# A change to a kernel

A Trainium2 kernel in raw Bass. Each change is traced through the code before it is run; then its result is given, and at the end why.

## The inputs

From the reference program:

~~~python
D_MODEL = 1024
BATCH = 1
SEQ = 256
DEPTH = 1
N_META = 16
RET_HEADS = 8
RET_QK_DIM = 128
RET_V_DIM = 128
RET_CHUNK = 128
ROPE_BASE = 10000.0
LRU_WIDTH = D_MODEL
LRU_BLOCKS = 4
LRU_BLOCK = LRU_WIDTH // LRU_BLOCKS
CONV_WIDTH = 4
LRU_C = 8.0
FFN_HIDDEN = ((8 * D_MODEL // 3 + 255) // 256) * 256
RET_QK = RET_HEADS * RET_QK_DIM
RET_V = RET_HEADS * RET_V_DIM
IN_COLS = 2 * RET_QK + 2 * RET_V + 2 * LRU_WIDTH + 2 * D_MODEL
NORM_EPS = 1e-6
CHUNK = 64
D_MIX = D_MODEL
D_MLSTM = D_MIX // 2
N_MLSTM_HEADS = 4
DH_MLSTM = D_MLSTM // N_MLSTM_HEADS
CONV_W = 4
D_GMLP = D_MIX - D_MLSTM
N_GMLP_GROUPS = 8
DG_GMLP = D_GMLP // N_GMLP_GROUPS
GMLP_BLOCK = 128
D_IN = 4 * D_MLSTM + 2 * N_MLSTM_HEADS + 2 * D_GMLP
N_EXPERT_GROUPS = 4
EXPERTS_PER_GROUP = 8
N_EXPERTS = N_EXPERT_GROUPS * EXPERTS_PER_GROUP
TOP_K = 2
D_FF_EXPERT = 512
MOE_BLOCK = 128
EPS = 1e-6
_drawn_inputs = setup_inputs
def setup_inputs(seed=0):
    out = dict(first_inputs(seed))
    for name, value in second_inputs(seed + 1).items():
        if name != "x":
            out[name + "_2"] = value
    return out
def setup_inputs(seed=0):
    import zlib
    import numpy as np
    out = dict(_drawn_inputs(seed))
    spreads = {}
    factors = {'lru_ba': 64.0,
     'lru_bx': 44.841,
     'b_igate_2': 64.0,
     'g_mlstm_out_2': 12.014,
     'g_gmlp_v_2': 49.28,
     'b_spatial_2': 64.0,
     'g_gmlp_out_2': 11.611,
     'b_router_group_2': 48.812,
     'b_router_expert_2': 24.703,
     'final_g_2': 8.382,
     'ffn_norm_w': 2.741,
     'norm2_g_2': 7.123}
    for name, (base, spread) in spreads.items():
        noise = np.random.default_rng([zlib.crc32(name.encode()), seed]).standard_normal(out[name].shape)
        drawn = base * np.exp(spread * noise) if base else spread * noise
        out[name] = __import__('jax').numpy.asarray(drawn.astype(out[name].dtype))
    for name, factor in factors.items():
        out[name] = (out[name] * factor).astype(out[name].dtype)
    return out
~~~

## The kernel

This version passes the check below. Parts that the changes do not touch are left out, as marked.

~~~python
from contextlib import ExitStack
import numpy as np
import concourse.bass as bass
from concourse import mybir
F32 = mybir.dt.float32
F32R = mybir.dt.float32r
ALU = mybir.AluOpType
ACT = mybir.ActivationFunctionType
AX = mybir.AxisListType
P = 128
D = 1024
KT = D // P
T = 256
# ... lines 14 to 17 left out
NE = 32
# ... lines 19 to 21 left out
NS = 3
CAP = 64
NFIX = 4
# ... lines 25 to 67 left out
class Tally:
    def __init__(self, sem):
        self.sem, self.n = sem, 0
# ... lines 71 to 118 left out
def build(nc, io, out):
    with ExitStack() as ctx:
        def sb(name, shape, dt=F32):
            return ctx.enter_context(nc.sbuf_tensor(name, shape, dt))
        def sem(name):
            return ctx.enter_context(nc.semaphore(name))
        ring = sb("ring", [P, NS, 4096])
        R = sb("R", [P, NREG, RSZ])
        xm = R[0:NM, 3, 0:1024]
        rot = sb("rot", [P, 3, 128])
        st = sb("st", [P, 4, 512])
        par = sb("par", [P, 168])
        ident = sb("ident", [P, P])
        desc = R[:, 0, 2048:2112]
        wif = R[:, 0, 2112:2176].rearrange("p (k n) -> p k n", k=KT)
        wr = sb("wr", [P, KT, 36])
        rb = sb("rb", [P, 36])
        bif = sb("bif", [4, 2])
        sml = R[:, 5, 2048:2176]
        psum = [ctx.enter_context(nc.psum_tensor(f"pb{i}", [P, 512], F32)) for i in range(8)]
        with ExitStack() as cut:
            def sbr(name, shape):
                return cut.enter_context(nc.sbuf_tensor(name, shape, F32R))
            wh, wl = sbr("wh", [P, NW, 1024]), sbr("wl", [P, NW, 1024])
            ah, al = sbr("ah", [P, KT, TT]), sbr("al", [P, KT, TT])
            bh, bl = sbr("bh", [P, KT, T]), sbr("bl", [P, KT, T])
        ext = sb("ext", [P, 14592])
        tmpb = sb("tmpb", [P, 2, 512])
        wh8, wl8 = sb("wh8", [P, KT, 8], F32R), sb("wl8", [P, KT, 8], F32R)
        den = sb("den", [P, 8])
        c1 = sb("c1", [P, 16])
        eid = sb("eid", [1, 40], mybir.dt.int32)
        live = sb("live", [1, 40], mybir.dt.int32)
        flag = sb("flag", [P, 1], mybir.dt.int32)
        def reg(i, cols=None, n=None):
            v = R[:, i, :]
            return v[:, 0:cols].rearrange("p (a b) -> p a b", a=n) if n else v
        def flat(v):
            return v.rearrange("p a b -> p (a b)")
        X = reg(0, 2048, 2)
        prow = [R[:, 9, 0:128], R[:, 9, 128:256]]
        w_lru = R[:, 6:8, :].rearrange("p a b -> p (a b)")[:, 0:4096].rearrange("p (a g k n) -> p a g k n", a=2, g=4, k=2)
        XS = reg(2, 2048, 2)
# ... lines 162 to 177 left out
        wsp = R[:, 1, 1024:2048].rearrange("p (g s) -> p g s", g=8)
        sq = reg(1)[:, 1024:2048].rearrange("p (a b) -> p a b", a=2)
        QK, qkT, cqT = reg(3, 2048, 2), R[:, 4, 0:8 * 259].rearrange("p (a b) -> p a b", a=8), reg(5, 2048, 8)
        VE = R[:, 6, 0:2 * 4 * 132].rearrange("p (t h d) -> p t h d", t=2, h=4)
        SO, UG = reg(7, 1024, 2), R[:, 7, 1024:2048].rearrange("p (a b) -> p a b", a=2)
        VG = reg(1, 1024, 2)
        gif = sml[:, 112:128].rearrange("p (t c) -> p t c", t=2)
        acol = sml[:, 64:80].rearrange("p (t x h) -> p t x h", t=2, x=2)
# ... lines 186 to 191 stand in the diff
            (0, 128), (128, 256), (256, 288), (288, 320), (320, 352), (352, 384), (384, 896)))
        def rows(j):
            v = R[0:4, 9, 1024:2048] if j < 4 else R[0:4, 6, 1056:2080]
            return v.rearrange("p (j t) -> p j t", j=4)[:, j % 4, :]
        def gates2(i):
            return tmpb[:, i - 1, :]
        def prods(i):
            return st[:, i - 1, :]
# ... lines 200 to 211 left out
        g2rows = par[:, P + n_page2 + KT:P + n_page2 + 2 * KT]
# ... lines 213 to 216 left out
        s_desc, s_x, s_par, s_lru, s_c, s_dec = (sem(n) for n in ("d_desc", "d_x", "d_par", "d_lru", "d_c", "d_dec"))
        s_spa, s_c2, s_c3, s_out = (sem(n) for n in ("d_spa", "d_c2", "d_c3", "d_out"))
        s_ring = [sem(f"d_ring{i}") for i in range(NS + 4)]
        s_part, s_parT, s_lpad, s_spl, s_spa_ = (sem(n) for n in ("par_turned", "par_columns", "lru_pad", "splus", "splus_act"))
        s_sq, s_nv, s_np, s_xs, s_nt, s_nh, s_nl = (sem(n) for n in (
            "squares", "mean", "rstd", "x_scaled", "x_turned", "x_hi", "x_lo"))
        s_hi, s_lo, s_mm = sem("w_hi"), sem("w_lo"), sem("w_products")
        s_ea, s_ev = sem("out_by_act"), sem("out_by_dve")
        s_lt, s_lruT, s_conv, s_gm, s_gate = (sem(n) for n in ("lin_turned", "lruT", "conv", "gate_products", "gates"))
        s_sa, s_sc, s_sqr = sem("scan_act"), sem("scan_dve"), sem("scan_sqrt")
        s_rot, s_rt, s_qk = sem("rotated"), sem("rot_turned"), sem("qkT")
        s_hs, s_hd, s_ho, s_hc = (sem(n) for n in ("head_scores", "head_decayed", "head_out", "head_copied"))
        s_zt, s_zm, s_zh, s_zl = (sem(n) for n in ("z_turned", "z_product", "z_hi", "z_lo"))
        s_on, s_op, s_og = sem("o_mean"), sem("o_rstd"), sem("o_gated")
        s_gt, s_gh, s_gl = sem("go_turned"), sem("go_hi"), sem("go_lo")
# ... lines 232 to 238 stand in the diff
        s_wt, s_ws = sem("ws_turned"), sem("ws_masked")
        s_ms, s_md, s_me, s_mo, s_my = (sem(n) for n in ("m_scores", "m_weights", "m_exp", "m_out", "m_scaled"))
        s_vs, s_vn, s_vp, s_sp, s_gy = (sem(n) for n in ("vg_squares", "vg_dve", "vg_rstd", "spatial", "gated"))
        s_y, s_yp, s_yt, s_yh, s_yl = (sem(n) for n in ("y_dve", "y_rstd", "y_turned", "y_hi", "y_lo"))
        s_one = sem("ones")
        s_lg, s_rt_d, s_rt_a, s_rk = sem("logits"), sem("route_dve"), sem("route_act"), sem("ranks")
        s_sel, s_gx, s_xga, s_xgd = sem("selected"), sem("gathered"), sem("gather_act"), sem("gather_dve")
# ... lines 246 to 251 stand in the diff
        assert N0 == len(PROJ)
        pieces, PIECES = [], []
        for i, (_, _, kn, _, n) in enumerate(chunks):
# ... lines 255 to 277 left out
            EV.append(n_out["D"])
        def pieces_of(name):
            return PIECES[NAMES.index(name)]
# ... lines 281 to 290 stand in the diff
            if s == NS + 2:
                return R[:, 1:5:3, 0:2048]
            if s == NS + 3:
                return R[:, 7:9, :].rearrange("p a b -> p (a b)")[:, 0:4096].rearrange("p (j n) -> p j n", j=2)
            return ext[:, (s - NS) * 4096:(s - NS + 1) * 4096].rearrange("p (j n) -> p j n", j=2)
# ... lines 296 to 313 left out
        def sync(e):
            e.dma_start(ident[:, :], io["ident"]).then_inc(s_x, 16)
            e.dma_start(xm, io["meta_tokens"]).then_inc(s_x, 16)
            for t in range(2):
                e.dma_start(X[:, t, :], io["x"][0, t * P:(t + 1) * P, :]).then_inc(s_x, 16)
            for name, page, at, n in cuts[1::2]:
                e.dma_start(prow[page][at:at + n, :], par_rows(name)).then_inc(s_par, 16)
            for i, (w, k0, kn, c0, n) in enumerate(chunks):
                if i >= NS:
                    e.wait_ge(s_lo, PIECES[i - NS][-1] + 1)
                src = w[k0 * P:(k0 + kn) * P, c0:c0 + n].rearrange("(k p) n -> p k n", p=P)
                e.dma_start(ring_view(i), src).then_inc(s_ring[i % NS], 16)
# ... lines 326 to 339 left out
            e.wait_ge(s_mm, ACC["o21"])
            fixed(5)
            fixed(6)
# ... lines 343 to 349 stand in the diff
                        continue
                    for j in range(2):
                        if m % 6 == 0:
                            if p == NFIX // 2 and j == 0:
                                e.wait_ge(s_eid, 4)
                            which[j] = e.value_load(eid[0:1, 2 * p + j:2 * p + j + 1], min_val=0, max_val=NE - 1)
                            used[j] = e.value_load(live[0:1, 2 * p + j:2 * p + j + 1], min_val=0, max_val=1)
                        v = w[bass.ds(which[j], 1)].rearrange("a (p k) n -> p (a k) n", k=per)[:, k0:k0 + kn, :]
                        e.dma_start(chunk_view(m)[:, j], v, cond=used[j] == 1, cond_hint=True).then_inc(s_ring[chunk_slot(m)], 16)
                for i in range(2):
                    e.wait_ge(s_ln, 3 + 4 * i + 1)
                    e.dma_start(out[0, i * P:(i + 1) * P, :], X[:, i, :]).then_inc(s_out, 16)
# ... lines 362 to 368 left out
        def gpsimd(e):
# ... lines 370 to 373 left out
            for i in range(3):
                m = SPAN[i][1]
                e.wait_ge(s_nv, i + 1)
                power(sml[0:m, i:i + 1], m).then_inc(s_np, 1)
# ... lines 378 to 393 left out
            e.dma_start(reg(7)[:, 0:H1 * TT], io["dec"]).then_inc(s_dec, 16)
            e.wait_ge(s_on, 1)
            power(sml[:, 48:64]).then_inc(s_op, 1)
            e.wait_ge(s_nv, 4)
            power(sml[:, 1:3]).then_inc(s_np, 1)
# ... lines 399 to 405 left out
            power(sml[:, 108:110]).then_inc(s_f1p, 1)
            e.wait_ge(s_f1, 6)
            power(sml[:, 1:3]).then_inc(s_f1p, 1)
# ... lines 409 to 413 left out
            power(yss).then_inc(s_yp, 1)
            e.wait_ge(s_y, N_YN)
            e.dma_start(tab, io["place"]).then_inc(s_c3, 16)
# ... lines 417 to 422 stand in the diff
                    power(sml[:, 110 + i:111 + i]).then_inc(s_lp, 1)
            e.wait_ge(s_rt_d, N_FLAG)
            over = e.value_load(flag[0:1, 0:1], min_val=0, max_val=1)
# ... lines 426 to 429 left out
        def tensor(e):
            def turn(o, i, n):
                return e.transpose(o, i, ident[0:n, 0:n])
# ... lines 433 to 479 left out
            turn(psum[6][:, 128:128 + n_page2], prow[1][0:n_page2, :], n_page2).then_inc(s_part, 1)
# ... lines 481 to 869 left out
            for k in range(KT):
                if k >= 4:
                    e.wait_ge(s_nl, 21 + k)
                for i in range(2):
                    t = e.matmul(psum[i][:, 0:36], xT[:, k, i * P:(i + 1) * P], wr[:, k, :], start=k == 0, stop=k == KT - 1)
            t.then_inc(s_lg, 1)
            CH = st[:, 0, :].rearrange("p (a i n) -> p a i n", a=8, i=2)[:, 6]
            e.wait_ge(s_rt_d, N_CH)
            e.wait_ge(s_c3, 32)
            e.matmul(psum[1][:, 0:32], U, CH[:, 0, :], start=True, stop=True)
            e.matmul(psum[1][:, 32:64], ONE, CH[:, 0, :], start=True, stop=False)
            e.matmul(psum[1][:, 32:64], U, CH[:, 1, :], start=False, stop=True)
# ... lines 882 to 925 stand in the diff
                    t.then_inc(s_ch, 1)
# ... lines 927 to 992 stand in the diff
                experts(PAIRS[0])
# ... lines 994 to 1007 stand in the diff
                return e.activation(square[0:m, 0:w], src, ACT.Square, accum_out=dst)
            state = [0]
            def hi():
# ... lines 1011 to 1019 left out
                e.activation(cut_view(wh, c), ring_view(i)[:, k:k + kn, :], Copy).then_inc(s_hi, 1)
            def two(g, dst, b, sem_in, sem_out):
                e.wait_ge(sem_in, g % 4 + 1)
                e.activation(dst, psum[b][:, :].rearrange("p (a b) -> p a b", a=2), Copy).then_inc(sem_out, 1)
            def norm_hi():
                for k in range(KT):
                    e.wait_ge(s_nt, k + 1)
                    e.activation(ah[:, k, :], psum[k][:, 0:TT], Copy, scale=pc("mix_norm_w", k)).then_inc(s_nh, 1)
            def x_hi(r, j0, b, dst, scale):
                e.wait_ge(s_nt, 8 * r + j0 + 2)
                for k in (j0, j0 + 1):
                    e.activation(dst[:, k, :], psum[b][:, (k - j0) * T:(k - j0 + 1) * T], Copy,
                                 scale=pc(scale, k)).then_inc(s_nh, 1)
# ... lines 1033 to 1036 left out
            for i in range(3):
# ... lines 1038 to 1040 left out
                total(xm if i == 0 else X[:, i - 1, :], sml[0:m, i:i + 1], m).then_inc(s_sq, 1)
# ... lines 1042 to 1044 left out
            e.activation(tmp8, tmp8, ACT.Exp, scale=-1.0).then_inc(s_spa_, 1)
            e.wait_ge(s_spl, 3)
            e.activation(tmp8, tmp8, ACT.Ln).then_inc(s_spa_, 1)
            def lin_copy(c):
                for k in range(4 * c, 4 * c + 4):
                    e.wait_ge(s_lt, k + 1)
                    e.activation(lruT[:, k, 3:275], psum[6 + k % 2][:, 0:TT], Copy).then_inc(s_lruT, 1)
# ... lines 1052 to 1055 left out
            def lin_out(c):
                e.wait_ge(s_mm, ACC[f"lru{c}", 1])
                e.activation(lin[:, 0, c * 512:(c + 1) * 512], psum[1 + 3 * c][:, :], Copy).then_inc(s_ea, 1)
            def v_out(c):
                for x, i in enumerate((1, 2, 0)):
# ... lines 1061 to 1063 left out
                    e.activation(o, psum[3 * c + x][0:m, :], Copy).then_inc(s_ea, 1)
            def rot_copy(n):
# ... lines 1066 to 1071 left out
                e.activation(dst[:, 4 * c:4 * c + 4, a0:a0 + m],
                             psum[6 + n % 2][:, 0:4 * m].rearrange("p (h t) -> p h t", h=4), Copy).then_inc(s_qk, 1)
            def head_out(h):
# ... lines 1075 to 1083 left out
                e.activation(O[:, :, h * P:(h + 1) * P], psum[b][:, 0:2 * P].rearrange("p (a b) -> p a b", a=2),
                             Copy).then_inc(s_hc, 1)
            def gate_out(name, dst, c, func, scaled=False):
                b = PROJ[NAMES.index(name)][2]
                for i in (1, 2):
                    e.wait_ge(s_mm, ACC[name, i])
                    e.activation(dst[:, i - 1, c * 512:(c + 1) * 512], psum[b[i - 1]][:, :], func,
                                 scale=sml[:, i:i + 1] if scaled else 1.0).then_inc(s_ea, 1)
# ... lines 1092 to 1231 left out
            for j in range(7):
                n = 512 if j < 5 else 256
                if j < 6:
# ... lines 1235 to 1243 left out
                    for i in (1, 2):
# ... lines 1245 to 1247 left out
                        e.activation(gates2(i)[:, 0:n], psum[i - 1][:, 0:n], ACT.Silu, scale=sml[:, i:i + 1]).then_inc(s_ea, 1)
# ... lines 1249 to 1259 left out
            for i in range(2):
# ... lines 1261 to 1264 left out
                total(X[:, i, :], sml[:, 108 + i:109 + i]).then_inc(s_f1a, 1)
            e.wait_ge(s_c, 144)
            e.activation(wh8[:, :, :], wif, Copy).then_inc(s_w8h, 1)
            for c in range(2):
                for q in range(4):
                    hi()
                    if c == 0 and q == 1:
                        for i in range(2):
                            e.wait_ge(s_f1, i + 1)
                            e.wait_ge(s_f1a, 2 + i)
                            total(XS[:, i, :], sml[:, 1 + i:2 + i]).then_inc(s_f1a, 1)
# ... lines 1276 to 1278 left out
                e.activation(QK[:, 0, c * 512:(c + 1) * 512], psum[3 * c][:, :], Copy, scale=sml[:, 1:2]).then_inc(s_ea, 1)
# ... lines 1280 to 1287 left out
            e.activation(rows(2), rows(2), ACT.Exp, scale=-1.0).then_inc(s_ra, 1)
# ... lines 1289 to 1294 left out
            e.activation(rows(0), rows(0), ACT.Exp, scale=-1.0).then_inc(s_ra, 1)
# ... lines 1296 to 1301 left out
            e.activation(flat(cqT), flat(cqT), ACT.Silu).then_inc(s_cs, 1)
# ... lines 1303 to 1307 left out
            def m_exp(h):
                e.wait_ge(s_md, 2 * h + 1)
                e.activation(tmpb[:, h % 2, 0:384], tmpb[:, h % 2, 0:384], ACT.Exp).then_inc(s_me, 1)
# ... lines 1311 to 1313 left out
            for i in (1, 2):
                e.wait_ge(s_mm, ACC["vm", i])
                e.activation(VE[:, i - 1, :, 0:128], psum[i - 1][:, :].rearrange("p (h d) -> p h d", h=4),
                             Copy, scale=sml[:, i:i + 1]).then_inc(s_ea, 1)
# ... lines 1318 to 1337 left out
            x_hi(3, 0, 2, xT, "norm2_g_2")
            x_hi(3, 2, 5, xT, "norm2_g_2")
            for i in (1, 2):
                e.wait_ge(*OUT["o21", i])
                e.wait_ge(*((s_sq, 6) if i == 2 else (s_vs, 2)))
# ... lines 1343 to 1392 stand in the diff
                        e.wait_ge(s_la, 1)
                    else:
                        e.wait_ge(s_ht, NQ)
                    total(X[:, i, :], sml[:, 110 + i:111 + i]).then_inc(s_la, 1)
# ... lines 1397 to 1402 left out
        def vector(e):
            mult, add, sub = ALU.mult, ALU.add, ALU.subtract
            state = [0]
            def lo():
# ... lines 1407 to 1412 left out
                e.tensor_tensor(cut_view(wl, c), ring_view(i)[:, k:k + kn, :], cut_view(wh, c), sub).then_inc(s_lo, 1)
            def two(g, dst, src, b, sem_in, sem_out):
                e.wait_ge(sem_in, g + 1)
                e.tensor_tensor(dst, psum[b][:, :].rearrange("p (a b) -> p a b", a=2), src, sub).then_inc(sem_out, 1)
            def mean(v, n):
                return e.tensor_scalar(v, v, 1.0 / n, EPS, mult, add)
            def norm_lo():
                for k in range(KT):
                    e.wait_ge(s_nh, k + 1)
                    e.scalar_tensor_tensor(al[:, k, :], psum[k][:, 0:TT], pc("mix_norm_w", k), ah[:, k, :], mult,
                                           sub).then_inc(s_nl, 1)
            def x_lo(r, j0, b, scale):
                e.wait_ge(s_nh, 8 * r + j0 + 2)
                for k in (j0, j0 + 1):
                    e.scalar_tensor_tensor(bl[:, k, :], psum[b][:, (k - j0) * T:(k - j0 + 1) * T], pc(scale, k), bh[:, k, :],
                                           mult, sub).then_inc(s_nl, 1)
            def norm_scale(i):
# ... lines 1430 to 1433 left out
                e.wait_ge(s_np, i + 1)
# ... lines 1435 to 1742 left out
            s1, ss = sml[:, 108:110], sml[:, 1:3]
# ... lines 1744 to 1934 left out
            mean(sml[:, 1:3], D).then_inc(s_nv, 1)
            L = st[:, 1, 0:72].rearrange("p (i n) -> p i n", i=2)
            M = st[:, 0, :].rearrange("p (a i n) -> p a i n", a=8, i=2)
# ... lines 1938 to 1947 left out
            e.wait_ge(s_np, 5)
# ... lines 1949 to 1993 left out
            CE, CI, BH, DD = M[:, 0, 0, :], M[:, 0, 1, :], M[:, 1, 0, :], M[:, 1, 1, :]
# ... lines 1995 to 2011 left out
            step(e.scalar_tensor_tensor(PV, RK, float(CAP), row(DD), ALU.is_lt, mult))
# ... lines 2013 to 2015 left out
            step(e.tensor_reduce(both(0), OH1, AX.X, add))
            step(e.tensor_tensor(OH2, OH2, PV, mult))
# ... lines 2018 to 2100 stand in the diff
                        e.tensor_tensor(v, v, psum[4 + 2 * i + n][:, :], add).then_inc(s_ln, 1)
                    e.wait_ge(s_la, i + 1)
                    mean(s_, D).then_inc(s_ln, 1)
                    e.wait_ge(s_lp, i + 1)
                    e.scalar_tensor_tensor(X[:, i, :], X[:, i, :], s_, fg, mult, mult).then_inc(s_ln, 1)
# ... lines 2106 to 2136 left out
~~~

## The check

Each version is built for the chip and then run in the instruction-level simulator with its race detector on. The run must end, and the outputs must be finite and agree with the reference within bounds. A version can fail by a data race, a semaphore race, a deadlock, NaN or inf, wrong values, a read of memory that it has not written, or a refusal by the build. The simulator fills memory that was never written with NaN and refuses most reads of bytes that still belong to an earlier tile. The race detector takes semaphore waits and drains, with what follows from them, as order. Queue order serves between TensorE's matmuls and transposes, except in the row-tile case below; on another engine it does not order a compute instruction's write after an earlier compute instruction's read, whatever the distance. It also counts as data races, when nothing orders them, two engines on one PSUM bank and 32-partition quadrant, reads included; two matmuls from different row tiles of one tiling mode into one bank and quadrant; and two Pool instructions in which different Q7 cores both read or both write the same 16 partitions, the cores being counted from each operand's start partition. A wait on an engine's compute instruction covers its earlier compute instructions. Most reads of SBUF or PSUM bytes last written under another tensor's name are refused, padding included.

## Change 1, to the kernel above

~~~diff
--- before.py
+++ after.py
@@ -186,6 +186,7 @@
         WS = R[:, 3, 0:1024].rearrange("p (g t) -> p g t", g=8)
         Y = reg(2, 2048, 2)
         yss, vss, gss = sml[:, 80:88], sml[:, 88:90], sml[:, 90:106]
+        XH, XL = (v.bitcast(F32R).rearrange("p (a b) -> p a b", a=2) for v in (R[:, 2, 0:2048], R[:, 5, 0:2048]))
         tab, c40 = R[:, 6, 1024:1920], R[0:1, 6, 1920:1960]
         xT = ext[:, 12288:14336].rearrange("p (k t) -> p k t", k=8)
         U, ONE, OWN, OWN64, START, ONE32, IOTA = (tab[:, a:b] for a, b in (
@@ -232,7 +233,7 @@
         s_m, s_mt, s_mh, s_ml = sem("mixed"), sem("mixed_turned"), sem("mixed_hi"), sem("mixed_lo")
         s_ft, s_fh, s_fl, s_h2 = (sem(n) for n in ("hidden_turned", "hidden_hi", "hidden_lo", "residual"))
         s_f1, s_f1a, s_f1p = sem("final_dve"), sem("final_squares"), sem("final_rstd")
-        s_dn, s_xn = sem("down_half"), sem("x_normed")
+        s_dn, s_xn, s_xl = sem("down_half"), sem("x_normed_hi"), sem("x_normed_lo")
         s_w8h, s_w8l, s_gif, s_gia = sem("if_hi"), sem("if_lo"), sem("if_products"), sem("if_copied")
         s_qt, s_qc, s_cq, s_cs = sem("qk_turned"), sem("qk_copied"), sem("qk_conv"), sem("qk_silu")
         s_ra, s_rd, s_rc, s_rr = sem("rows_act"), sem("rows_dve"), sem("rows_turned"), sem("rows_columns")
@@ -246,6 +247,7 @@
         s_ch, s_sg, s_hp, s_htp, s_ht = (sem(n) for n in ("chunk_used", "silu", "hidden", "hid_turned", "hidT"))
         s_ypa, s_ypd, s_cb, s_sw, s_swp, s_swt = (sem(n) for n in (
             "down_act", "down_dve", "combined", "sel_weights", "sel_turned", "swT"))
+        s_pg = sem("weight_positions")
         s_eid, s_ln, s_lp, s_la = sem("block_experts"), sem("last_dve"), sem("last_rstd"), sem("last_squares")
         chunks = weight_chunks(io)
         N0 = len(chunks)
@@ -281,10 +283,9 @@
         def ring_turn(i):
             return s_ring[i % NS], 16 * (i // NS + 1)
         ra_, rb_, rc_ = ((N0 + i) % NS for i in range(NS))
-        once = [ra_, NS + 3, NS + 2, rb_, rc_, NS, NS + 1]
-        turns = once[0:1] + once[2:]
+        slots = [ra_, NS + 3, NS + 2, rb_, rc_, NS, NS + 1]
         def chunk_slot(m):
-            return once[m] if m < 7 else turns[(m - 7) % 6]
+            return slots[m % 7]
         def slot_view(s):
             if s < NS:
                 return ring[:, s, :].rearrange("p (j n) -> p j n", j=2)
@@ -343,7 +344,7 @@
             def experts(NQ):
                 which, used = [None, None], [None, None]
                 for m in range(7, 6 * NQ):
-                    e.wait_ge(s_ch, 1 if m == 7 else m - 5)
+                    e.wait_ge(s_ch, m - 6)
                     w, p, per, k0, kn = chunk_source(m)
                     if 2 * p < NFIX:
                         fixed(m)
@@ -417,6 +418,11 @@
             e.dma_start(c40, io["blocks"]).then_inc(s_c3, 16)
             e.wait_ge(s_nv, 5)
             power(sml[:, 1:3]).then_inc(s_np, 1)
+            e.wait_ge(s_np, 5)
+            for i in range(2):
+                e.wait_ge(s_xn, i + 1)
+                e.scalar_tensor_tensor(XL[:, i, :], X[:, i, :], sml[:, 1 + i:2 + i], XH[:, i, :], ALU.mult,
+                                       ALU.subtract).then_inc(s_xl, 1)
             def experts():
                 for i in range(2):
                     e.wait_ge(s_ln, 3 + 4 * i)
@@ -882,44 +888,41 @@
             e.matmul(psum[1][:, 64:96], ONE, CH[:, 0, :], start=True, stop=False)
             e.matmul(psum[1][:, 64:96], ONE, CH[:, 1, :], start=False, stop=True).then_inc(s_rk, 1)
             def experts(NQ):
-                SEL, SWT, XG, YP, SW, HP, HT = expert_tiles()
-                def gather(g, k):
-                    b = 2 + k % 2 if g == 0 else 2
+                SEL, SELT, WCOL, XG, YH, YL, SW, HP, HT = expert_tiles()
+                NG = NQ // 2
+                def gather(g, kk):
+                    b = 2 + kk % 2 if g == 0 else 2
                     e.wait_ge(s_sel, 5 * g + 5)
-                    if g == 0 and k >= 2:
-                        e.wait_ge((s_xga, s_xgd)[k % 2], k // 2)
+                    if g == 0 and kk >= 2:
+                        e.wait_ge((s_xga, s_xgd)[kk % 2], 1)
                     if g:
-                        if k % 2:
-                            e.wait_ge(s_xga, 4 * g + k // 2 + 1)
+                        if kk % 2:
+                            e.wait_ge(s_xga, 2 * g + kk // 2 + 1)
+                        elif g == 1 and kk == 0:
+                            e.wait_ge(s_xga, 2)
                         else:
-                            p = 4 * (g - 1) + k // 2
-                            if p % 4 == 0:
-                                e.wait_ge(s_swt, 2 * g)
-                            if p:
-                                e.wait_ge(s_ypd, p)
-                    for i in range(2):
-                        t = e.matmul(psum[b][:, :], XS[:, i, k::KT], SEL[:, g % 2, i, :], start=i == 0, stop=i == 1)
+                            e.wait_ge(s_ypd, 2 * (2 * (g - 1) + kk // 2))
+                    for k in (2 * kk, 2 * kk + 1):
+                        for i in range(2):
+                            for x in (XL, XH):
+                                t = e.matmul(psum[b][:, (k % 2) * 256:(k % 2 + 1) * 256], x[:, i, k::KT], SEL[:, g % 2, i, :],
+                                             start=i == 0 and x is XL, stop=i == 1 and x is XH)
                     t.then_inc(s_gx, 1)
-                def weights_turn(g, i):
-                    e.wait_ge(s_sw, 4 * g + 2 * i + 2)
-                    if g == 0:
-                        e.wait_ge(s_xga, 4)
-                        e.wait_ge(s_xgd, 4)
-                    elif i == 0:
-                        e.wait_ge(s_ypa, 4 * g)
-                    else:
-                        e.wait_ge(s_ypd, 4 * g)
-                    for c in range(4):
-                        t = turn(psum[3 - i][:, c * P:(c + 1) * P], SW[:, i, c * P:(c + 1) * P], P)
+                def weights_turn(g):
+                    e.wait_ge(s_sw, 4 * g + 4)
+                    e.wait_ge(s_hp, 2 * g + 1)
+                    for c in range(2):
+                        for i in range(2):
+                            t = turn(psum[1][:, (2 * c + i) * P:(2 * c + i + 1) * P], SW[:, i, c * P:(c + 1) * P], P)
                     t.then_inc(s_swp, 1)
                 def products(m, b):
                     p, h = m // 6, m % 6 // 2
-                    g, off = p // 4, (p % 4) * P
+                    g, off = p // 2, (p % 2) * P
                     w = chunk_view(m)
                     e.wait_ge(*chunk_here(m))
                     for k in range(4):
                         kk = 4 * h + k
-                        e.wait_ge((s_xga, s_xgd)[kk % 2], 4 * g + kk // 2 + 1)
+                        e.wait_ge((s_xga, s_xgd)[kk // 2 % 2], 2 * g + kk // 4 + 1)
                         for j in range(2):
                             t = e.matmul(psum[b][64 * j:64 * j + 64, :], XG[g % 2][:, kk, off + 64 * j:off + 64 * j + 64],
                                          w[:, j, k, :], start=kk == 0, stop=kk == 7)
@@ -927,66 +930,67 @@
                 def hidden_turn(p):
                     e.wait_ge(s_hp, p + 1)
                     if p:
-                        e.wait_ge(s_ypa, p)
-                    if p % 4 == 0 and p < 4 * (NQ // 4):
-                        e.wait_ge(s_swt, 2 * (p // 4) + 2)
+                        e.wait_ge(s_ypd, 2 * p - 1)
+                    else:
+                        e.wait_ge(s_xgd, 2)
                     for k in range(4):
-                        t = turn(psum[3][:, k * P:(k + 1) * P], HP[p % 2][:, k::4], P)
+                        t = turn(psum[3][:, k * P:(k + 1) * P], HP[:, k::4], P)
                     t.then_inc(s_htp, 1)
-                def combine(p):
-                    e.wait_ge(s_swt, 2 * (p // 4) + 2)
-                    e.wait_ge(s_ypa, p + 1)
-                    e.wait_ge(s_ypd, p + 1)
+                def combine(p, i):
+                    e.wait_ge(s_swt, p // 2 + 1)
+                    e.wait_ge(s_ypd, 2 * p + 2)
                     for n in range(2):
-                        for i in range(2):
-                            t = e.matmul(psum[4 + 2 * i + n][:, :], SWT[:, (p // 4) % 2, p % 4, i * P:(i + 1) * P],
-                                         YP[:, p % 2, n * 512:(n + 1) * 512], start=p == 0, stop=p == NQ - 1)
+                        for y in (YL, YH):
+                            t = e.matmul(psum[4 + 2 * i + n][:, :], SELT[:, p % 2, i * P:(i + 1) * P],
+                                         y[:, n * 512:(n + 1) * 512], start=p == 0 and y is YL, stop=p == NQ - 1 and y is YH)
                     t.then_inc(s_cb, 1)
                 def down(p, more):
                     e.wait_ge(s_ht, p + 1)
-                    if more:
-                        e.wait_ge(s_xgd, 4 * (p // 4 + 1) + p % 4 + 1)
-                    elif p:
-                        e.wait_ge(s_ypd, p)
                     for c in range(2):
                         m = 6 * p + 4 + c
                         w = chunk_view(m)
                         e.wait_ge(*chunk_here(m))
-                        for k in range(2):
-                            kk = 2 * c + k
-                            for n in range(2):
+                        for n in range(2):
+                            if c == 0 and n == 1:
+                                if more:
+                                    e.wait_ge(s_xgd, 2 * (p // 2 + 1) + p % 2 + 1)
+                                elif p:
+                                    e.wait_ge(s_ypd, 2 * p)
+                            for k in range(2):
+                                kk = 2 * c + k
                                 for j in range(2):
-                                    t = e.matmul(psum[3 - n][64 * j:64 * j + 64, :], HT[:, p % 2, kk, 64 * j:64 * j + 64],
+                                    t = e.matmul(psum[3 - n][64 * j:64 * j + 64, :], HT[:, kk, 64 * j:64 * j + 64],
                                                  w[:, j, k, 512 * n:512 * n + 512], start=kk == 0, stop=kk == 3)
                         t.then_inc(s_ch, 1)
                 e.wait_ge(s_rt_d, N_POS)
-                e.wait_ge(s_xn, 2)
+                e.wait_ge(s_xl, 2)
                 for p in range(NQ):
-                    g = p // 4 + 1
-                    more = g < NQ // 4
+                    g = p // 2 + 1
+                    more = g < NG
                     if p:
                         e.wait_ge(s_hp, p)
                     for h in range(2):
                         if p == 0:
-                            for k in range(4 * h, 4 * h + 4):
-                                gather(0, k)
+                            gather(0, 2 * h)
+                            gather(0, 2 * h + 1)
                         products(6 * p + 2 * h, 0)
+                        if p % 2 and h == 0:
+                            e.wait_ge(s_swt, p // 2 + 1)
                         products(6 * p + 2 * h + 1, 1)
-                    if p == 0:
-                        weights_turn(0, 0)
-                        weights_turn(0, 1)
                     if more:
-                        gather(g, 2 * (p % 4))
+                        gather(g, 2 * (p % 2))
+                    if p:
+                        combine(p - 1, 0)
                     hidden_turn(p)
                     if more:
-                        gather(g, 2 * (p % 4) + 1)
+                        gather(g, 2 * (p % 2) + 1)
                     if p:
-                        combine(p - 1)
+                        combine(p - 1, 1)
+                    if p % 2 == 0:
+                        weights_turn(p // 2)
                     down(p, more)
-                    if more and p % 4 == 3:
-                        weights_turn(g, 0)
-                        weights_turn(g, 1)
-                combine(NQ - 1)
+                combine(NQ - 1, 0)
+                combine(NQ - 1, 1)
             e.wait_ge(s_rt_d, N_FLAG)
             over = e.value_load(flag[0:1, 0:1], min_val=0, max_val=1)
             with e.If(over == 1):
@@ -994,14 +998,14 @@
             with e.Else():
                 experts(PAIRS[1])
         def expert_tiles():
-            SEL = R[:, 3, 0:2048].rearrange("p (z i n) -> p z i n", z=2, i=2)
-            SWT = R[:, 5, 0:2048].rearrange("p (z q n) -> p z q n", z=2, q=4)
-            XG = [v.rearrange("p (k n) -> p k n", k=8) for v in (
-                ext[:, 8192:12288], R[:, 7:9, :].rearrange("p a b -> p (a b)")[:, 0:4096])]
-            YP = ext[:, 12288:14336].rearrange("p (s n) -> p s n", s=2)
-            SW = R[:, 9, 1024:2048].rearrange("p (s n) -> p s n", s=2)
-            HT = st[:, 2:4, :].rearrange("p s (k n) -> p s k n", k=4)
-            return SEL, SWT, XG, YP, SW, [tmpb[:, 0, :], tmpb[:, 1, :]], HT
+            SEL = R[:, 3, 0:1024].bitcast(F32R).rearrange("p (z i n) -> p z i n", z=2, i=2)
+            SELT = R[:, 3, 1024:1536].bitcast(F32R).rearrange("p (q n) -> p q n", q=2)
+            SW = R[:, 3, 1536:2048].rearrange("p (i n) -> p i n", i=2)
+            WCOL = sml[:, 16:18]
+            XG = [ext[:, a:a + 2048].rearrange("p (k n) -> p k n", k=8) for a in (8192, 10240)]
+            YH, YL = ext[:, 12288:13312].bitcast(F32R), ext[:, 13312:14336].bitcast(F32R)
+            HT = st[:, 2, :].rearrange("p (k n) -> p k n", k=4)
+            return SEL, SELT, WCOL, XG, YH, YL, SW, tmpb[:, 0, :], HT
         def scalar(e):
             Copy = ACT.Copy
             def total(src, dst, m=P, w=D):
@@ -1343,50 +1347,42 @@
                 total(X[:, i - 1, :], sml[:, i:i + 1]).then_inc(s_sq, 1)
             e.wait_ge(s_np, 5)
             for i in range(2):
-                e.activation(XS[:, i, :], X[:, i, :], Copy, scale=sml[:, 1 + i:2 + i]).then_inc(s_xn, 1)
+                e.activation(XH[:, i, :], X[:, i, :], Copy, scale=sml[:, 1 + i:2 + i]).then_inc(s_xn, 1)
             M = st[:, 0, :].rearrange("p (a i n) -> p a i n", a=8, i=2)
             e.wait_ge(s_rt_d, 3)
             e.activation(M[:, 1, :, 0:4], M[:, 0, :, 0:4], ACT.Exp).then_inc(s_rt_a, 1)
             e.wait_ge(s_rt_d, 29)
             e.activation(c1[:, 14:16], c1[:, 14:16], ACT.Exp).then_inc(s_rt_a, 1)
             def experts(NQ):
-                SEL, SWT, XG, YP, SW, HP, HT = expert_tiles()
-                def gather_out(g, k):
-                    e.wait_ge(s_gx, 8 * g + k + 1)
+                SEL, SELT, WCOL, XG, YH, YL, SW, HP, HT = expert_tiles()
+                NG = NQ // 2
+                def gather_out(g, kk):
+                    e.wait_ge(s_gx, 4 * g + kk + 1)
                     if g >= 2:
-                        e.wait_ge(s_ch, 24 * (g - 1) - 2)
-                    e.activation(XG[g % 2][:, k, :], psum[2][:, :], Copy, scale=g2rows[:, k:k + 1]).then_inc(s_xga, 1)
-                def weights_out(g, i):
-                    e.wait_ge(s_swp, 2 * g + i + 1)
-                    if g >= 2:
-                        e.wait_ge(s_cb, 4 * g - 4)
-                    if g == 0:
-                        e.wait_ge(s_eid, 4)
-                    e.activation(SWT[:, g % 2, :, i * P:(i + 1) * P], psum[3 - i][:, :].rearrange("p (q n) -> p q n", q=4),
-                                 Copy).then_inc(s_swt, 1)
+                        e.wait_ge(s_ch, 12 * g - 14)
+                    for k in (2 * kk, 2 * kk + 1):
+                        t = e.activation(XG[g % 2][:, k, :], psum[2][:, (k % 2) * 256:(k % 2 + 1) * 256], Copy,
+                                         scale=g2rows[:, k:k + 1])
+                    t.then_inc(s_xga, 1)
                 for p in range(NQ):
-                    g = p // 4 + 1
-                    more = g < NQ // 4
-                    s = p % 2
+                    g = p // 2 + 1
+                    more = g < NG
                     if p == 0:
-                        for k in range(0, 8, 2):
-                            gather_out(0, k)
+                        gather_out(0, 0)
+                        gather_out(0, 2)
                     e.wait_ge(s_ch, 6 * p + 3)
-                    if p >= 2:
-                        e.wait_ge(s_hp, p - 1)
-                    e.activation(st[:, s, :], psum[0][:, :], ACT.Silu).then_inc(s_sg, 1)
-                    if p == 0:
-                        weights_out(0, 0)
-                        weights_out(0, 1)
+                    if p:
+                        e.wait_ge(s_hp, p)
+                    e.activation(st[:, 0, :], psum[0][:, :], ACT.Silu).then_inc(s_sg, 1)
                     if more:
-                        gather_out(g, 2 * (p % 4))
+                        gather_out(g, 2 * (p % 2))
+                    e.wait_ge(s_swt, p // 2 + 1)
                     e.wait_ge(s_ch, 6 * p + 6)
-                    if p >= 2:
-                        e.wait_ge(s_cb, p - 1)
-                    e.activation(YP[:, s, 0:512], psum[3][:, :], Copy).then_inc(s_ypa, 1)
-                    if more and p % 4 == 3:
-                        weights_out(g, 0)
-                        weights_out(g, 1)
+                    if p:
+                        e.wait_ge(s_cb, 2 * p)
+                    for n in range(2):
+                        e.activation(YH[:, n * 512:(n + 1) * 512], psum[3 - n][:, :], Copy,
+                                     scale=WCOL[:, p % 2:p % 2 + 1]).then_inc(s_ypa, 1)
                 for i in range(2):
                     e.wait_ge(s_ln, 4 * i + 2)
                     if i:
@@ -2018,83 +2014,98 @@
             step(e.tensor_reduce(both(2), OH2, AX.X, add))
             assert route.n == N_POS
             def experts(NQ):
-                SEL, SWT, XG, YP, SW, HP, HT = expert_tiles()
-                S2 = R[:, 6, 0:1024].rearrange("p (i n) -> p i n", i=2)
-                pg = sml[:, 4:8]
-                def positions(g):
-                    e.tensor_scalar(pg, c1[:, 0:4], -512.0 * g, None, add).then_inc(s_sel, 1)
-                def select(g, i):
-                    s1 = SEL[:, g % 2, i, :]
+                SEL, SELT, WCOL, XG, YH, YL, SW, HP, HT = expert_tiles()
+                NG = NQ // 2
+                S2 = R[:, 6, 0:256]
+                pg = [sml[:, 4:8], sml[:, 24:28]]
+                iota = IOTA[:, 0:256]
+                def select(g):
+                    q = pg[0]
+                    e.tensor_scalar(q, c1[:, 0:4], -256.0 * g, None, add).then_inc(s_sel, 1)
                     e.wait_ge(s_sel, 5 * g + 1)
                     if g >= 2:
-                        e.wait_ge(s_gx, 8 * (g - 1))
-                    e.tensor_scalar(s1, IOTA, pg[:, i:i + 1], None, ALU.is_equal).then_inc(s_sel, 1)
-                    e.wait_ge(s_sel, 5 * g + 2 * i + 2)
-                    e.scalar_tensor_tensor(s1, IOTA, pg[:, 2 + i:3 + i], s1, ALU.is_equal, add).then_inc(s_sel, 1)
-                def select_weights(g, i):
-                    s2, w = S2[:, i, :], SW[:, i, :]
+                        e.wait_ge(s_gx, 4 * (g - 1))
+                    for i in range(2):
+                        s1 = SEL[:, g % 2, i, :]
+                        e.tensor_scalar(s1, iota, q[:, i:i + 1], None, ALU.is_equal).then_inc(s_sel, 1)
+                        e.wait_ge(s_sel, 5 * g + 2 * i + 2)
+                        e.scalar_tensor_tensor(s1, iota, q[:, 2 + i:3 + i], s1, ALU.is_equal, add).then_inc(s_sel, 1)
+                def select_weights(g):
+                    q = pg[1]
                     if g:
-                        e.wait_ge(s_swp, 2 * (g - 1) + i + 1)
-                    e.tensor_scalar(w, IOTA, pg[:, i:i + 1], c1[:, 12 + i:13 + i], ALU.is_equal, mult)
-                    e.tensor_scalar(s2, IOTA, pg[:, 2 + i:3 + i], c1[:, 14 + i:15 + i], ALU.is_equal, mult).then_inc(s_sw, 1)
-                    e.wait_ge(s_sw, 4 * g + 2 * i + 1)
-                    e.tensor_tensor(w, w, s2, add).then_inc(s_sw, 1)
-                def gather_out(g, k):
+                        e.wait_ge(s_swp, g)
+                    e.tensor_scalar(q, c1[:, 0:4], -256.0 * g, None, add).then_inc(s_pg, 1)
+                    e.wait_ge(s_pg, g + 1)
+                    for i in range(2):
+                        w = SW[:, i, :]
+                        e.tensor_scalar(w, iota, q[:, i:i + 1], c1[:, 12 + i:13 + i], ALU.is_equal, mult)
+                        if i:
+                            e.wait_ge(s_sw, 4 * g + 2)
+                        e.tensor_scalar(S2, iota, q[:, 2 + i:3 + i], c1[:, 14 + i:15 + i], ALU.is_equal, mult).then_inc(s_sw, 1)
+                        e.wait_ge(s_sw, 4 * g + 2 * i + 1)
+                        e.tensor_tensor(w, w, S2, add).then_inc(s_sw, 1)
+                def gather_out(g, kk):
                     b = 3 if g == 0 else 2
-                    e.wait_ge(s_gx, 8 * g + k + 1)
+                    e.wait_ge(s_gx, 4 * g + kk + 1)
                     if g >= 2:
-                        e.wait_ge(s_ch, 24 * (g - 1) - 2)
-                    e.tensor_scalar(XG[g % 2][:, k, :], psum[b][:, :], g2rows[:, k:k + 1], None, mult).then_inc(s_xgd, 1)
+                        e.wait_ge(s_ch, 12 * g - 14)
+                    for k in (2 * kk, 2 * kk + 1):
+                        t = e.tensor_scalar(XG[g % 2][:, k, :], psum[b][:, (k % 2) * 256:(k % 2 + 1) * 256], g2rows[:, k:k + 1],
+                                            None, mult)
+                    t.then_inc(s_xgd, 1)
+                def weights_out(g):
+                    e.wait_ge(s_swp, g + 1)
+                    if g:
+                        e.wait_ge(s_cb, 4 * g)
+                    e.tensor_reduce(WCOL, psum[1][:, :].rearrange("p (c t) -> p c t", c=2), AX.X, ALU.max)
+                    e.tensor_scalar(SELT, psum[1][:, :].rearrange("p (c t) -> p c t", c=2), 0.0, None,
+                                    ALU.is_gt).then_inc(s_swt, 1)
                 def block_experts():
-                    cmp = R[0:1, 5, 0:1280].rearrange("p (b e) -> p b e", b=40)
-                    ef = R[0:1, 5, 1280:1320]
-                    e.tensor_tensor(cmp, c40[0:1, :].unsqueeze(2).broadcast_to([1, 40, 32]),
-                                    CI[0:1, :].rearrange("p (a n) -> p a n", a=1).broadcast_to([1, 40, 32]),
+                    n = 40 - NFIX
+                    cmp = R[0:1, 9, 1024:1024 + 32 * n].rearrange("p (b e) -> p b e", b=n)
+                    ef = R[0:1, 6, 1960:1960 + n]
+                    e.tensor_tensor(cmp, c40[0:1, NFIX:40].unsqueeze(2).broadcast_to([1, n, 32]),
+                                    CI[0:1, :].rearrange("p (a n) -> p a n", a=1).broadcast_to([1, n, 32]),
                                     ALU.is_ge).then_inc(s_eid, 1)
                     e.wait_ge(s_eid, 1)
                     e.tensor_reduce(ef, cmp, AX.X, add).then_inc(s_eid, 1)
                     e.wait_ge(s_eid, 2)
-                    e.tensor_scalar(eid[:, :], ef, float(NE - 1), None, ALU.min).then_inc(s_eid, 1)
-                    e.tensor_scalar(live[:, :], ef, float(NE - 1), None, ALU.is_le).then_inc(s_eid, 1)
-                positions(0)
-                select(0, 0)
-                select(0, 1)
+                    e.tensor_scalar(eid[:, NFIX:40], ef, float(NE - 1), None, ALU.min).then_inc(s_eid, 1)
+                    e.tensor_scalar(live[:, NFIX:40], ef, float(NE - 1), None, ALU.is_le).then_inc(s_eid, 1)
+                select(0)
                 for p in range(NQ):
-                    g = p // 4 + 1
-                    more = g < NQ // 4
-                    s = p % 2
+                    g = p // 2 + 1
+                    more = g < NG
                     if p == 0:
                         gather_out(0, 1)
                         gather_out(0, 3)
                         block_experts()
-                        select_weights(0, 0)
-                        gather_out(0, 5)
-                        gather_out(0, 7)
-                        select_weights(0, 1)
-                    if p % 4 == 0 and more:
-                        positions(g)
-                        select(g, 0)
-                        select(g, 1)
+                        select(1)
+                        select_weights(0)
+                    if p % 2:
+                        if more:
+                            select_weights(g)
+                        if g + 1 < NG:
+                            select(g + 1)
                     e.wait_ge(s_ch, 6 * p + 4)
                     e.wait_ge(s_sg, p + 1)
-                    if p >= 2:
-                        e.wait_ge(s_htp, p - 1)
-                    e.tensor_tensor(HP[s], st[:, s, :], psum[1][:, :], mult).then_inc(s_hp, 1)
+                    if p:
+                        e.wait_ge(s_htp, p)
+                    e.tensor_tensor(HP, st[:, 0, :], psum[1][:, :], mult).then_inc(s_hp, 1)
                     e.wait_ge(s_htp, p + 1)
-                    if p >= 2:
-                        e.wait_ge(s_ch, 6 * p - 6)
-                    e.tensor_copy(HT[:, s], psum[3][:, :].rearrange("p (k n) -> p k n", k=4)).then_inc(s_ht, 1)
+                    if p:
+                        e.wait_ge(s_ch, 6 * p)
+                    e.tensor_copy(HT, psum[3][:, :].rearrange("p (k n) -> p k n", k=4)).then_inc(s_ht, 1)
                     if more:
-                        gather_out(g, 2 * (p % 4) + 1)
-                    e.wait_ge(s_ch, 6 * p + 6)
-                    if p >= 2:
-                        e.wait_ge(s_cb, p - 1)
-                    e.tensor_copy(YP[:, s, 512:1024], psum[2][:, :]).then_inc(s_ypd, 1)
-                    if more and p % 4 == 3:
-                        select_weights(g, 0)
-                        select_weights(g, 1)
-                e.wait_ge(s_cb, NQ)
+                        gather_out(g, 2 * (p % 2) + 1)
+                    if p % 2 == 0:
+                        weights_out(p // 2)
+                    for n in range(2):
+                        e.wait_ge(s_ypa, 2 * p + n + 1)
+                        e.scalar_tensor_tensor(YL[:, n * 512:(n + 1) * 512], psum[3 - n][:, :], WCOL[:, p % 2:p % 2 + 1],
+                                               YH[:, n * 512:(n + 1) * 512], mult, sub).then_inc(s_ypd, 1)
                 for i in range(2):
+                    e.wait_ge(s_cb, 2 * NQ - 1 + i)
                     s_ = sml[:, 110 + i:111 + i]
                     for n in range(2):
                         v = X[:, i, n * 512:(n + 1) * 512]
~~~

### Trace

1. The diff, in order.
   - XH/XL: F32R views of R2 and R5.
   - Semaphores s_xl and s_pg added.
   - chunk_slot becomes `slots[m % 7]`; sync waits `s_ch, m - 6`.
   - Pool computes XL.
   - PE: gather in 256-column groups, transposed selection on psum[1], split combine, new waits in down.
   - expert_tiles: new layout in R3, ext 8192:14336, st[:,2], one HP, sml[16:18].
   - ACT: XH, paired gather_out, one Silu tile st[:,0], YH.
   - DVE: select on 256 columns, weights_out, block_experts moved to R9 and R6, YL, and a new order of calls at p=0.

2. Weight slots. Does a reload overwrite a chunk still in use? Chunk 7 goes to the slot of chunk 0 and waits s_ch 1; chunk 12 follows chunk 5 and waits 6. The increments come in chunk order: 6p to 6p+3 in products, then 6p+4 and 6p+5 in down. XG[1] no longer lies in R7:9, which slot NS+3 now reuses; it is at ext 10240:12288, and the ext slots end at 8192. chunk_here is left out, so its count per slot cannot be read. The slot reuse itself closes.

3. XL. `e.scalar_tensor_tensor(XL[:, i, :], X..., XH...)` on Pool has only SBUF operands. It waits s_np 5 and s_xn i+1, so XH is written. PE waits s_xl 2, which covers XH as well. R5 0:2048 ends before sml at 2048. block_experts has left R5, so it does not collide with XL.

4. Gather at g=0. kk=0 goes to bank 2, kk=1 to bank 3. kk=2 waits s_xga 1, and kk=3 waits s_xgd 1. Each bank holds two 256-column groups. The first is complete before the second starts, so a start flag that clears the bank's bits harms nothing (the Trainium skill's PSUM page: clearing changes bits, not data). At g=1, kk=0 waits s_xga 2. kk=1 waits s_xga 3, and kk=2 waits s_ypd 2, the last reader of bank 2 in down(0). The banks close.

5. psum[1]. weights_turn(0) waits s_hp 1, after the product's reader. p=1 waits s_swt 1 before products into bank 1. p=2 has h=0 unguarded by s_swt, but its wait s_hp 2 covers the read at p=1. At g=1, weights_out waits s_cb 4, which is combine(1,1), issued before weights_turn(1). No cycle appears there.

6. SELT and YH/YL. combine(0,0) needs s_swt 1 and s_ypd 2. ACT overwrites YH at p=1 after s_cb 2, both halves of combine(0). DVE's YL follows through s_ypa 3. The wait in down is placed before n=1, the first use of bank 2; bank 3 is freed by s_ht p+1. Shapes: SELT is [P,2,256] and psum[1] viewed as c=2 is [P,2,256]. Both close.

7. DVE scratch. pg[0] is rewritten by select(1) after gather_out(0,3), whose s_gx wait follows PE's wait on s_sel 5. For S2, i=1 waits `s_sw, 4g+2`, and the next group waits s_swp g. Overwrites here follow the earlier reads.

8. block_experts. cmp is R9 1024:2176, 36*32 = 1152 words. R has at least 2176 words per region, since sml ends there. ef is R6 1960:1996, just after c40. Only eid[4:40] is written. Sync loads from index 4 up, after s_eid 4. Its first instruction also reads `CI[0:1, :]`. By `CE, CI, BH, DD = M[:, 0, 0, :], M[:, 0, 1, :]...` and `M = st[:, 0, :]...`, CI is st[:,0,32:64].

9. Who overwrites st[:,0] next? ACT at p=0: `e.activation(st[:, 0, :], psum[0][:, :], ACT.Silu)`, all 512 columns, partition 0 included. Its waits are s_gx 1 and 3 (gather_out(0,0) and (0,2)) and `e.wait_ge(s_ch, 6 * p + 3)`, which is 3. `if p:` omits the s_hp wait at p=0. Does s_ch 3 imply that DVE has read CI?

10. PE up to s_ch 3 waits on the following.
    - Start: N_POS on s_rt_d, then s_xl 2.
    - gather: s_sel 5, s_xga 1, s_xgd 1.
    - products 0 and 1: kk 0..3, that is s_xga 1 and s_xgd 1.
    - products 2: kk 4,5 give `(s_xga, s_xgd)[0]` at 2; kk 6,7 give s_xgd at 2.
    - The chunk DMAs 0 to 2, which are fixed and independent of s_eid.
    
    The highest DVE event reached is therefore s_xgd 2.

11. DVE's order at p=0 is select(0), gather_out(0,1), gather_out(0,3), block_experts. s_xgd 2 is incremented by gather_out(0,3), before the CI read. A wait on it covers earlier instructions, not later ones. N_POS and s_sel 5 are earlier still. Sync waits s_eid 4 only at m=12, whose slot is used long after.

12. The code before the change had eight gathers. Product 2 needed kk=7, hence s_xgd 4, whose instruction gather_out(0,7) came after block_experts. That chain ordered the CI read before Silu. Fusing gathers in pairs moves the last g=0 DVE gather ahead of block_experts, and the chain is gone. The deleted `e.wait_ge(s_eid, 4)` in ACT's weights_out came after Silu, so it was not the guard.

13. Could another route close it? ACT's own `e.wait_ge(s_swt, ...)` comes after the p=0 Silu. ACT's earlier route waits (s_rt_d 3, 29) precede the CI read. CI is needed by the compare with c40, and no printed line rebinds it. The read of partition 0, st[:,0,32:64] by DVE and the write by ACT are unordered.

14. Weighing. Slots, banks, the transposed selection and the F32R operands trace cleanly, with chunk_here unseen. The unordered pair of step 13 exists in both branches of the overflow test. DVE would likely read first in time, so values may well stay right, but for these two instructions the detector takes only waits and drains, with what follows from them, as order. The forecast is a data race on st[:,0] between block_experts and the first Silu.

Verdict before the run: it fails with a data race (chance of passing: 6 in 100).

### Result

The version was refused by the build.

~~~text
ValueError: I-3424: Engine Pool is invalid for TensorScalarPtr instruction. Must be DVE. A scalar_tensor_tensor runs only on the Vector engine (DVE), and the compiler refuses the program. Use nc.vector.scalar_tensor_tensor
  line 2145, in kernel: build(nc, io, out)
  line 2124, in build: block.gpsimd(gpsimd)
  line 424, in gpsimd: e.scalar_tensor_tensor(XL[:, i, :], X[:, i, :], sml[:, 1 + i:2 + i], XH[:, i, :], ALU.mult,
~~~

## Trying a fix

The message says that Pool may not run the `scalar_tensor_tensor` at line 424 of `gpsimd`; the instruction belongs to DVE. Step 3 checked only operands and waits there. Change 1 added that call, twice, to form XL. A repair can compute the same residual on DVE, after XH, X and the rstd in `sml[:, 1:3]` exist and before PE's `e.wait_ge(s_xl, 2)`. DVE already waits `s_np, 5` while routing, and ACT issues XH before its first routing Exp, so the place after `assert route.n == N_POS` serves, and no product has to be parked as it would on Pool. No other printed Pool call has this form. The refusal also hides the race of steps 9 to 13: the first Silu overwrites CI in `st[:, 0, :]` with no order after `block_experts` reads it. ACT needs `s_eid` 1 first.

~~~diff
--- before.py
+++ after.py
@@ -419,9 +419,4 @@
             e.wait_ge(s_nv, 5)
             power(sml[:, 1:3]).then_inc(s_np, 1)
-            e.wait_ge(s_np, 5)
-            for i in range(2):
-                e.wait_ge(s_xn, i + 1)
-                e.scalar_tensor_tensor(XL[:, i, :], X[:, i, :], sml[:, 1 + i:2 + i], XH[:, i, :], ALU.mult,
-                                       ALU.subtract).then_inc(s_xl, 1)
             def experts():
                 for i in range(2):
@@ -1374,4 +1369,5 @@
                     if p:
                         e.wait_ge(s_hp, p)
+                    e.wait_ge(s_eid, 1)
                     e.activation(st[:, 0, :], psum[0][:, :], ACT.Silu).then_inc(s_sg, 1)
                     if more:
@@ -2014,4 +2010,8 @@
             step(e.tensor_reduce(both(2), OH2, AX.X, add))
             assert route.n == N_POS
+            for i in range(2):
+                e.wait_ge(s_xn, i + 1)
+                e.scalar_tensor_tensor(XL[:, i, :], X[:, i, :], sml[:, 1 + i:2 + i], XH[:, i, :], mult,
+                                       sub).then_inc(s_xl, 1)
             def experts(NQ):
                 SEL, SELT, WCOL, XG, YH, YL, SW, HP, HT = expert_tiles()
~~~

DVE accepts the instruction, and it already writes F32R residuals such as `al`. `s_xl` still reaches 2. The `s_eid` wait puts the CI read before the first Silu; it needs only `s_gx` 4, which PE issues before the products that end at `s_ch` 3, so no cycle arises. Risks are left-out routing scratch in R5 or `sml[:, 1:3]`, the slot counts in `chunk_here`, stale uses of R9 beyond 2048, and another fault that the build refusal hid. A pass is more likely than not. Chance of passing: 72 in 100.

The patched version was refused by the build.

~~~text
DOES NOT COMPILE: [INTERNAL_ERROR] [NCC_INLA001] Unhandled exception with message: === BIR verification failed ===
Reason: Instruction output is consumed by FP32r matmult I-10385 but is not rounded to FP32r
Instruction: I-53
Opcode: DMACopy
Instruction Source: (DMACopy: I-53)Source Kernel "kernel:"File "kernel.py",line 317
Output index: 0
Argument AP:
Access Pattern: [[22000,16],[1,1024]]
Offset: 6600
Memory Location: {R}@SB<0,65664>(128x88000)#Internal DebugInfo: <R||[128, 10, 2200]>
[cut]
~~~

### A second try, on top of the first

The run shows that the Pool refusal is gone and that a fault it hid now shows. The message, cut at its end, says that a DMACopy at line 317, offset 6600, writes 16 partitions of R that an FP32r matmul consumes unrounded. With 2200 words a region, 6600 is R[0:16, 3, 0:1024], the load of `xm`. Change 1 made SEL a bitcast of R, so the build's check takes an old float32 write for the operand's source. XH, XL and SELT are bitcasts of R too, and YH and YL lie in ext over xT. The operands need tensors that only F32R instructions write. The kernel already does this with `cut`: wh to bl release their place to ext. F32R tensors entered and released just before R and ext give the same bytes, at no cost in space.

~~~diff
--- before.py
+++ after.py
@@ -124,4 +124,6 @@
             return ctx.enter_context(nc.semaphore(name))
         ring = sb("ring", [P, NS, 4096])
+        with ExitStack() as same:
+            R_r = same.enter_context(nc.sbuf_tensor("R_r", [P, NREG, RSZ], F32R))
         R = sb("R", [P, NREG, RSZ])
         xm = R[0:NM, 3, 0:1024]
@@ -143,4 +145,6 @@
             ah, al = sbr("ah", [P, KT, TT]), sbr("al", [P, KT, TT])
             bh, bl = sbr("bh", [P, KT, T]), sbr("bl", [P, KT, T])
+        with ExitStack() as same:
+            ext_r = same.enter_context(nc.sbuf_tensor("ext_r", [P, 14592], F32R))
         ext = sb("ext", [P, 14592])
         tmpb = sb("tmpb", [P, 2, 512])
@@ -187,5 +191,5 @@
         Y = reg(2, 2048, 2)
         yss, vss, gss = sml[:, 80:88], sml[:, 88:90], sml[:, 90:106]
-        XH, XL = (v.bitcast(F32R).rearrange("p (a b) -> p a b", a=2) for v in (R[:, 2, 0:2048], R[:, 5, 0:2048]))
+        XH, XL = (v.rearrange("p (a b) -> p a b", a=2) for v in (R_r[:, 2, 0:2048], R_r[:, 5, 0:2048]))
         tab, c40 = R[:, 6, 1024:1920], R[0:1, 6, 1920:1960]
         xT = ext[:, 12288:14336].rearrange("p (k t) -> p k t", k=8)
@@ -994,10 +998,10 @@
                 experts(PAIRS[1])
         def expert_tiles():
-            SEL = R[:, 3, 0:1024].bitcast(F32R).rearrange("p (z i n) -> p z i n", z=2, i=2)
-            SELT = R[:, 3, 1024:1536].bitcast(F32R).rearrange("p (q n) -> p q n", q=2)
+            SEL = R_r[:, 3, 0:1024].rearrange("p (z i n) -> p z i n", z=2, i=2)
+            SELT = R_r[:, 3, 1024:1536].rearrange("p (q n) -> p q n", q=2)
             SW = R[:, 3, 1536:2048].rearrange("p (i n) -> p i n", i=2)
             WCOL = sml[:, 16:18]
             XG = [ext[:, a:a + 2048].rearrange("p (k n) -> p k n", k=8) for a in (8192, 10240)]
-            YH, YL = ext[:, 12288:13312].bitcast(F32R), ext[:, 13312:14336].bitcast(F32R)
+            YH, YL = ext_r[:, 12288:13312], ext_r[:, 13312:14336]
             HT = st[:, 2, :].rearrange("p (k n) -> p k n", k=4)
             return SEL, SELT, WCOL, XG, YH, YL, SW, tmpb[:, 0, :], HT
~~~

Each F32R operand now belongs to a tensor whose only writers are the Copy, selection and residual instructions with F32R output, so no DMA counts as its source. The released tensors should share R's and ext's places, and the printed code reads those bytes under R or ext only before they are rewritten. Risks are a left-out line that reads them later, an allocator that places them elsewhere, and the race and value checks, which have not yet run. A pass is likely but not sure. Chance of passing: 71 in 100.

The patched version passed the check.

The run confirms that the build accepts the residual on DVE and the F32R operands under `R_r` and `ext_r`; the patched version was not run on a chip. Moving the call to DVE cures the first refusal. The second try answers the second one by name alone: in both versions the same instructions write the operands with F32R output, and only the tensors to which the operands belong differ. XL gives up its place on Pool beside DVE's routing. Pool could likely form it with `tensor_tensor` and a broadcast rstd instead. The wait `s_eid` 1 supplies the order missing in steps 9 to 13, but no run tested it alone.

## Why change 1 failed

Two rules of the build decide, and both come from its messages. `scalar_tensor_tensor` belongs to DVE whatever its operands and waits. The Trainium skill's GPSIMD page bars Pool from PSUM, which is a separate rule that this call kept.

The second rule, by its message and this run, is that a load such as the one at line 317, which writes the tensor of an FP32r matmul's operand without rounding to FP32r, is refused, even where the value consumed is written rounded. A bitcast changes the dtype of a view but leaves the bytes in the tensor that the float32 DMA wrote. The check counted that early DMA although the selection instructions rewrite SEL with F32R output before the matmul reads it. With the operands under separate F32R tensors, meant to share those bytes, the build passed.

Before the change both rules were kept. ACT wrote the scaled rows into XS, the gather multiplied float32 views, and no residual was formed on Pool. The other high and low parts lie in tensors declared F32R, and their printed residuals are formed on DVE.

On a chip. The build refuses this version, so no program exists and nothing reaches a chip.

The trace in hindsight. Step 3 went wrong. It quoted the Pool call and accepted it because it "has only SBUF operands". That tests Pool's memory access, and assumes that Pool can run the operation at all. The printed code gave a cue: every other visible `scalar_tensor_tensor` stands in `vector`, so this is the only one on Pool.

Step 14 says that the F32R operands "trace cleanly", but no step examined which float32 writes reach the bitcast views, and the second run's message names such a write on SEL's bytes. The cue was again in the print: `wh`, `wl`, `ah`, `al`, `bh` and `bl` are declared F32R, while the new operands were views of float32 tensors that DMAs also write.

The race of steps 8 to 13 recounts correctly: `CI` is `st[:, 0, 32:64]`, `s_ch` 3 needs only `s_xgd` 2, and `gather_out(0, 3)` precedes `block_experts()`. Both refusals came before the race check, and the patched version already holds the ACT wait, so no run showed this race.

To carry over. When a change adds a compute instruction to Pool, check that Pool accepts that operation as well as that its operands avoid PSUM. A fused `scalar_tensor_tensor` is refused there. When a change feeds a matmul through an F32R bitcast, check also which float32 writes reach the same tensor.
